# A change to a kernel

A Trainium2 kernel in Tile. Each change is traced through the code before it is run; then its result is given, and at the end why.

## The inputs

From the reference program:

~~~python
D_MODEL = 1024
BATCH = 1
SEQ = 512
DEPTH = 1
GMLP_WIDTH = 512
GMLP_GROUPS = 8
GMLP_HEAD = GMLP_WIDTH // GMLP_GROUPS
CHUNK = 128
S5_WIDTH = 256
S5_GROUP_CH = 16
S5_GROUPS = S5_WIDTH // S5_GROUP_CH
S5_STATE = 64
P_TOTAL = 2 * GMLP_WIDTH + S5_WIDTH + 2 * D_MODEL
N_EXPERTS = 16
CAPACITY_FACTOR = 2
EXPERT_FF = 2048
EPS = 1e-6
D_MIX = D_MODEL
D_LRU = D_MIX // 2
LRU_HEADS = 8
LRU_HEAD_DIM = D_LRU // LRU_HEADS
LRU_CONV = 4
LRU_C = 8.0
D_RET = D_MIX - D_LRU
RET_HEADS = 4
RET_HEAD_DIM = D_RET // RET_HEADS
RET_CHUNK = 128
ROPE_BASE = 10000.0
D_IN = 2 * D_LRU + 4 * D_RET
SPLITS = (D_LRU, 2 * D_LRU, 2 * D_LRU + D_RET, 2 * D_LRU + 2 * D_RET, 2 * D_LRU + 3 * D_RET)
D_FF = 3 * D_MODEL
FFN_CONV = 3
NORM_EPS = 1e-6
_drawn_inputs = setup_inputs
def setup_inputs(seed=0):
    out = dict(first_inputs(seed))
    for name, value in second_inputs(seed + 1).items():
        if name != "x":
            out[name + "_2"] = value
    return out
def setup_inputs(seed=0):
    import zlib
    import numpy as np
    out = dict(_drawn_inputs(seed))
    spreads = {}
    factors = {'b_gate': 5.367,
     'gmlp_ln_g': 4.205,
     'gmlp_ln_b': 3.741,
     's5_lam_re': 64.0,
     's5_b_re': 2.79,
     's5_b_im': 2.812,
     's5_c_im': 2.756,
     's5_b_glu': 8.0,
     'norm2_g': 2.862,
     'lru_gate_a_b_2': 29.639,
     'lru_gate_x_b_2': 8.0,
     'ret_norm_gain_2': 3.051,
     'ffn_conv_b_2': 4.537,
     'lru_norm_gain_2': 2.677}
    for name, (base, spread) in spreads.items():
        noise = np.random.default_rng([zlib.crc32(name.encode()), seed]).standard_normal(out[name].shape)
        drawn = base * np.exp(spread * noise) if base else spread * noise
        out[name] = __import__('jax').numpy.asarray(drawn.astype(out[name].dtype))
    for name, factor in factors.items():
        out[name] = (out[name] * factor).astype(out[name].dtype)
    return out
~~~

## The kernel

This version passes the check below. Parts that the changes do not touch are left out, as marked.

~~~python
import math
from contextlib import ExitStack
import numpy as np
import concourse.bass as bass
import concourse.tile as tile
from concourse import mybir
F32 = mybir.dt.float32
F32R = mybir.dt.float32r
I32 = mybir.dt.int32
AF = mybir.ActivationFunctionType
ALU = mybir.AluOpType
PSUM = bass.MemoryType.PSUM
P = 128
D = 1024
TOK = 512
NTT = TOK // P
KD = D // P
W2PI_INV = 1.0 / (2.0 * math.pi)
MAGIC = 12582912.0
def _split_const(v, bits, parts):
    out = []
    for _ in range(parts - 1):
# ... lines 23 to 25 left out
        out.append(h)
        v -= h
    out.append(float(np.float32(v)))
# ... lines 29 to 32 left out
class K:
# ... lines 34 to 42 left out
    def split(self, src, hi, lo, g=None):
        if g is None:
            self.nc.scalar.activation(hi, src, AF.Copy)
            self.nc.vector.tensor_tensor(lo, src, hi.bitcast(F32), op=ALU.subtract)
        else:
            self.nc.scalar.activation(hi, src, AF.Copy, scale=g)
            self.nc.vector.scalar_tensor_tensor(lo, src, g, hi.bitcast(F32), op0=ALU.mult, op1=ALU.subtract)
    def mm3(self, out, lh, ll, rh, rl, start, stop):
# ... lines 51 to 53 left out
        t.matmul(out, ll, rh, start=False, stop=stop)
    def cmul(self, eng, orr, oi, ar, ai, br, bi, t1, t2):
        eng.tensor_tensor(t1, ar, br, op=ALU.mult)
        eng.tensor_tensor(t2, ai, bi, op=ALU.mult)
        eng.tensor_tensor(orr, t1, t2, op=ALU.subtract)
        eng.tensor_tensor(t1, ar, bi, op=ALU.mult)
        eng.tensor_tensor(t2, ai, br, op=ALU.mult)
        eng.tensor_tensor(oi, t1, t2, op=ALU.add)
# ... lines 62 to 112 left out
    def s5_small(self, sp, tp, S):
# ... lines 114 to 117 left out
        sm = sp.tile([P, 14, 16], F32, name="s5sm")
# ... lines 119 to 126 left out
        sc = sp.tile([P, 2, 16], F32, name="s5sc")
# ... lines 128 to 146 left out
        tw = sp.tile([P, 2, 512], F32, name="s5tw")
        S["tw"] = tw
        tv = lambda q, m, c: tw[:, q, :m * c].rearrange("p (m c) -> p m c", m=m)
        pw = sp.tile([P, 2, 9, 16], F32, name="s5pw")
# ... lines 151 to 156 left out
        while m < 8:
# ... lines 158 to 162 left out
        self.s5_kc(sp, S, 0)
# ... lines 164 to 180 left out
        bb = sp.tile([P, 2, 16, 16], F32, name="s5bb")
        bf = lambda q: q[:, :, None].to_broadcast([P, 16, 16])
        self.cmul(v, bb[:, 0], bb[:, 1], bc[:, 0], bc[:, 1], bf(fr), bf(fi), tv(0, 16, 16), tv(1, 16, 16))
        bn = sp.tile([P, 16, 16], F32, name="s5bn")
# ... lines 185 to 187 left out
        w8 = sp.tile([P, 2, 16], F32, name="s5w8")
        w4 = sp.tile([P, 2, 16], F32, name="s5w4")
        self.cmul(v, w4[:, 0], w4[:, 1], c1, s1, c1, s1, t1, t2)
        self.cmul(v, w8[:, 0], w8[:, 1], w4[:, 0], w4[:, 1], w4[:, 0], w4[:, 1], t1, t2)
        self.cmul(v, w4[:, 0], w4[:, 1], w8[:, 0], w8[:, 1], w8[:, 0], w8[:, 1], t1, t2)
        renorm(w4[:, 0], w4[:, 1])
        R8 = sm[:, 12]
        v.tensor_tensor(R8, R1, R1, op=ALU.mult)
        v.tensor_tensor(R8, R8, R8, op=ALU.mult)
        v.tensor_tensor(R8, R8, R8, op=ALU.mult)
        S["w8"], S["R8"] = w4, R8
# ... lines 199 to 212 stand in the diff
            s = slice(8 * hf + 4 * d, 8 * hf + 4 * d + 4)
            st = 1 if d == 0 else -1
            gt1 = sp.tile([P, 4, 9, 16], F32, name="s5gt1")
            gt2 = sp.tile([P, 4, 9, 16], F32, name="s5gt2")
# ... lines 217 to 226 stand in the diff
        cb = lambda q: bb[:, q, s][:, :, None, :].to_broadcast([P, 4, 8, 16])
        self.cmul(eng, br[:, 0], br[:, 1], pb(0), pb(1), cb(0), cb(1), wt1, wt2)
        yield
        for q in range(2):
            pt = ps.tile([P, 4, P], F32, name="pt", tag="t")
            for j in range(4):
                nc.tensor.transpose(pt[:, j, :], br[:, q, j].rearrange("p t h -> p (t h)"), self.ident)
            nc.scalar.activation(S["bct"][:, hf, d, q], pt, AF.Copy)
        yield
    def s5_rot(self, S):
        v = self.nc.vector
        E, tw, dec = S["E"], S["tw"], S["dec"]
        v.tensor_copy(E[:, :, 0], S["w8"])
        tv = lambda q, m: tw[:, q, :m * 16].rearrange("p (m c) -> p m c", m=m)
        m = 1
        while m < 64:
            b = lambda q: E[:, q, m - 1:m].to_broadcast([P, m, 16])
            self.cmul(v, E[:, 0, m:2 * m], E[:, 1, m:2 * m],
                      E[:, 0, 0:m], E[:, 1, 0:m], b(0), b(1), tv(0, m), tv(1, m))
# ... lines 246 to 251 left out
    def s5_local(self, sp, ps, S, hf):
        nc = self.nc
        v = nc.vector
        gs = sp.tile([16, 2, 8, 8, 16], F32, name="s5gs", tag="gx")
        for d in range(2):
            pg = [ps.tile([P, 4, P], F32, name="pg%d" % q, tag="t") for q in range(2)]
            for j in range(4):
                a = 8 * hf + 4 * d + j
                for m, (bm, kk) in enumerate(((S["bb"][:, 0], S["kr"]), (S["bn"], S["ki"]))):
                    for g2 in range(2):
                        r = slice(g2 * 64, g2 * 64 + 64)
                        nc.tensor.matmul(pg[g2][0:16, j, :], bm[r, a, :], kk[r, a, d:d + 8, :],
                                         start=(m == 0), stop=(m == 1))
            for g2 in range(2):
                nc.scalar.activation(gs[:, d, g2::2].rearrange("p a t h -> p a (t h)"), pg[g2][0:16], AF.Copy)
            yield
        gc = slice(8 * hf, 8 * hf + 8)
        dsk = S["dsk"]
        eye = self.ident[0:16, None, 0:16].to_broadcast([16, 8, 16])
        v.tensor_tensor(dsk[:, gc], dsk[:, gc], eye, op=ALU.mult)
        v.tensor_tensor(gs[:, 0, :, 0, :], gs[:, 0, :, 0, :], gs[:, 1, :, 7, :], op=ALU.add)
        v.tensor_tensor(gs[:, 0, :, 0, :], gs[:, 0, :, 0, :], dsk[:, gc], op=ALU.add)
        for t in range(8):
            r = slice(16 * t, 16 * t + 16)
            nc.sync.dma_start(S["M"][r, gc, t:8, :], gs[:, 0, :, 0:8 - t, :])
            if t:
                nc.sync.dma_start(S["M"][r, gc, 0:t, :], gs[:, 1, :, 7 - t:7, :])
        yield
    def s5_run(self, sp, ps, S, s_c, yT, hf):
        nc = self.nc
        v = nc.vector
        U = sp.tile([P, 8, 64], F32, name="s5U", tag="br")
        pt = ps.tile([P, 8, 64], F32, name="pu", tag="t")
        for j in range(8):
            for th in range(2):
                nc.tensor.matmul(pt[th * 64:th * 64 + 64, j, :], s_c[:, 8 * hf + j].rearrange("c t h -> c (t h)"),
# ... lines 288 to 290 left out
        xr = sp.tile([P, 2, 2, 8, 64], F32, name="s5X", tag="gx")
        X, RT = xr[:, 0], xr[:, 1]
        T1, T2 = S["tw"][:, 0], S["tw"][:, 1]
        er = S["E"].rearrange("p q c a -> p q a c")
        r4 = lambda t: t.rearrange("p (a c) -> p a c", a=4)
        a1, a2, b1, b2 = r4(T1[:, :256]), r4(T1[:, 256:]), r4(T2[:, :256]), r4(T2[:, 256:])
        for d in range(2):
            V = []
            for q in range(2):
                pv = ps.tile([P, 4, 64], F32, name="pv", tag="t")
                for j in range(4):
                    for g2 in range(2):
                        r = slice(g2 * 64, g2 * 64 + 64)
                        nc.tensor.matmul(pv[r, j, :], S["bct"][:, hf, d, q, j, r], U[:, 2 * j + g2, :],
                                         start=True, stop=True)
                V.append(pv)
            yield
            s = slice(4 * d, 4 * d + 4)
            sa = slice(8 * hf + 4 * d, 8 * hf + 4 * d + 4)
            st = 1 if d == 0 else -1
            ec, es = er[:, 0, sa], er[:, 1, sa]
            v.tensor_tensor(a1, V[0][:, :, ::st], ec, op=ALU.mult)
            v.tensor_tensor(a2, V[1][:, :, ::st], es, op=ALU.mult)
            v.tensor_tensor(b1, V[1][:, :, ::st], ec, op=ALU.mult)
            v.tensor_tensor(b2, V[0][:, :, ::st], es, op=ALU.mult)
# ... lines 316 to 333 left out
        Y = sp.tile([P, 8, 4, 16], F32, name="s5Y", tag="s5gt1")
        pe = [ps.tile([P, 4, P], F32, name="py%d" % g2, tag="t") for g2 in range(2)]
        th_ = lambda t: t.rearrange("p t h -> p (t h)")
        for j in range(4):
            for g2 in range(2):
                r = slice(g2 * 64, g2 * 64 + 64)
                nc.tensor.matmul(pe[g2][r, j, :], U[:, 2 * j + g2, :], th_(S["M"][:, 8 * hf + 2 * j + g2]),
                                 start=True, stop=False)
            for n, (d, q) in enumerate(((0, 0), (0, 1), (1, 0), (1, 1))):
                a = 4 * d + j
                kk = S["kr"] if q == 0 else S["ki"]
                for g2 in range(2):
                    r = slice(g2 * 64, g2 * 64 + 64)
                    nc.tensor.matmul(pe[g2][r, j, :], RT[r, q, a, :], th_(kk[r, 8 * hf + a, 1 - d:9 - d, :]),
# ... lines 348 to 356 left out
        pr = slice(64 * hf, 64 * hf + 64)
        for hh in range(2):
            pt = ps.tile([P, 4, 2, 64], F32, name="pyt", tag="t")
            for j in range(4):
                nc.tensor.transpose(pt[0:64, j].rearrange("p a b -> p (a b)"),
                                    Y[:, 4 * hh + j].rearrange("p a h -> p (a h)"), self.ident)
            nc.scalar.activation(yv[pr, 4 * hh:4 * hh + 4], pt[0:64], AF.Gelu)
        yield
    def ring_tile(self, n=2048):
        p = self.rings[self.rn % len(self.rings)]
        self.rn += 1
        return p.tile([P, 2048], F32, name="wt%d" % self.rn, tag="w")[:, :n]
    def wload(self, src):
        a, b = [int(x) for x in src.shape[1:]]
# ... lines 371 to 379 stand in the diff
                sh = [int(x) for x in w.shape]
                m = int(np.prod(sh[1:]))
                hl = []
                for nm in ("wh", "wl"):
                    t = wp.tile([P, 512], F32R, name=nm, tag=nm, bufs=look + 1)[:, :m]
                    if len(sh) == 3:
                        t = t.rearrange("p (a b) -> p a b", a=sh[1])
                    hl.append(t)
                g = units[n][4] if len(units[n]) > 4 else None
                self.split(w, hl[0], hl[1], g)
                parts[n] = hl
        def start(n):
            if n < len(units) and units[n][0] is not None:
                units[n][0]()
        for n in range(load):
            start(n)
        for n in range(look):
            prep(n)
        for n, u in enumerate(units):
            start(n + load)
            prep(n + look)
            if u[2] is not None:
# ... lines 402 to 413 stand in the diff
    def block1(self):
        nc, i, tc = self.nc, self.i, self.tc
        v = nc.vector
        op = lambda st, name, bufs=1, **k: st.enter_context(tc.tile_pool(name=name, bufs=bufs, **k))
        stL, stR, stS, stM = ExitStack(), ExitStack(), ExitStack(), ExitStack()
        xp = self.xp
        wp = op(stL, "b1w")
        self.mp = op(stL, "b1m")
        tp = op(stL, "tmp", 2)
        psj = op(stL, "psj", 5, space=PSUM)
        pst = op(stL, "pst", 3, space=PSUM)
        ap = op(stR, "b1a", side="right")
        sp = op(stS, "s5", side="right")
        S = {}
# ... lines 428 to 437 stand in the diff
        S["bc"] = sp.tile([P, 4, 16, 16], F32, name="s5bc", tag="bc")
        nc.sync.dma_start(S["bc"], i["s5bc"].rearrange("p (a b c) -> p a b c", a=4, b=16))
        nc.sync.dma_start(self.ident, i["ident"])
        W = {}
        def ld(key, name, n, k):
            def f():
                W[key] = self.wload(i[name][n].rearrange("p (k n) -> p k n", k=k))
            return f
        ld("v0", "win", 1, 4)()
        x = xp.tile([P, NTT, D], F32, name="x0", tag="x")
        nc.sync.dma_start(x, i["x"].rearrange("(t p) d -> p t d", p=P))
        S["dsk"] = sp.tile([16, 16, 16], F32, name="s5dsk")
# ... lines 450 to 452 left out
        bs = ap.tile([P, 4, P], F32, name="bs")
        wgl = ap.tile([P, 2, 256], F32, name="wgl")
        self.s5_alloc(S)
        small = self.s5_small(sp, tp, S)
        next(small)
        xh = ap.tile([P, KD, TOK], F32R, name="xh")
        xl = ap.tile([P, KD, TOK], F32R, name="xl")
        pS = [(psj if j < 2 else pst).tile([P, 256], F32, name="ps%d" % j, tag="j" if j < 2 else "t") for j in range(4)]
# ... lines 461 to 467 stand in the diff
                for j in range(4):
                    self.mm3(pS[j], xh[:, k, j::4], xl[:, k, j::4], h, l, k == 0, k == KD - 1)
            def post():
                for j in range(4):
                    nc.scalar.activation(s_c[:, :, j, :], pS[j].rearrange("c (g h) -> c g h", g=16), AF.Copy)
            return (None, w, mm, post if k == KD - 1 else None)
        vu = xp.tile([P, 8, TOK], F32, name="vu", tag="x")
# ... lines 475 to 479 left out
        def v_unit(k):
            def mm(h, l):
                if k == 0:
                    pV.extend(psj.tile([P, 512], F32, name="pv%d" % t, tag="j") for t in range(NTT))
                for t in range(NTT):
                    ts = slice(t * P, (t + 1) * P)
                    self.mm3(pV[t], xh[:, k, ts], xl[:, k, ts], h, l, k == 0, k == KD - 1)
# ... lines 487 to 489 left out
            ldr = ld("v1", "win", 2, 4) if k == 4 else None
            return (ldr, lambda: W["v%d" % (k // 4)][:, k % 4], mm, post if k == KD - 1 else None)
        def cm_units(key, m, name, post, ldr=None, ps=None):
            box = []
            def unit(c):
                def mm(h, l):
                    if c == 0:
                        box.append(psj.tile([P, TOK], F32, name=name, tag="j"))
                    for k in range(4):
                        kk = 4 * c + k
                        self.mm3(box[0], h[:, k], l[:, k], xh[:, kk], xl[:, kk], kk == 0, kk == KD - 1)
                w = lambda: W[key][:, 4 * c:4 * c + 4, m * P:m * P + P]
                return (ldr if c == 0 else None, w, mm, (lambda: post(box[0])) if c else None)
            return [unit(0), unit(1)]
# ... lines 504 to 511 left out
        def bg_norm():
            for t in range(NTT):
                for hh in range(2):
                    junk = tp.tile([P, 512], F32, name="zz")
                    nc.scalar.activation(junk, x[:, t, hh * 512:hh * 512 + 512], AF.Square,
                                         accum_out=ss[:, t, hh:hh + 1])
# ... lines 518 to 520 left out
            self.rstd_v(tp, r1, s1, NTT, 1.0 / D, 1e-6, "r1")
            yield
            pb = pst.tile([P, TOK], F32, name="rb", tag="t")
# ... lines 524 to 550 left out
                v.tensor_scalar(s_c[:, :, j, :], s_c[:, :, j, :], rq[:, j:j + 1], None, op0=ALU.mult)
            yield
        yT = None
        def bg_early():
            yield from small
            tw = S["tw"]
            wt1 = tw[:, 0].rearrange("p (a t h) -> p a t h", a=4, t=8)
            wt2 = tw[:, 1].rearrange("p (a t h) -> p a t h", a=4, t=8)
# ... lines 559 to 578 stand in the diff
        units = [s_unit(k) for k in range(KD)] + [v_unit(k) for k in range(KD)]
        for m in range(4):
# ... lines 581 to 606 stand in the diff
                    nc.tensor.matmul(pz, wgl[:, k, m * P:(m + 1) * P], yT[:, k], start=(k == 0), stop=(k == 1))
                z = tp.tile([P, TOK], F32, name="zz")
                nc.scalar.activation(z, pz, AF.Sigmoid, bias=self.pc1[:, 24 + m:25 + m])
                yield
                v.tensor_tensor(z, z, yT[:, m], op=ALU.mult)
                self.split(z, bh[:, m], bl[:, m])
            for m in range(4):
                pz = pst.tile([P, NTT, P], F32, name="pz", tag="t")
                for n in range(NTT):
                    for g2 in range(2):
                        g = 2 * m + g2
                        nc.tensor.matmul(pz[g2 * 64:g2 * 64 + 64, n, :], vt[:, n, g * 64:g * 64 + 64], W["wsT"][:, g],
                                         start=True, stop=True)
                yield
                z = tp.tile([P, NTT, P], F32, name="zz")
                v.tensor_tensor(z, pz, bs[:, m][:, None, :].to_broadcast([P, NTT, P]), op=ALU.add)
# ... lines 623 to 649 stand in the diff
                    W["pup", ab] = pj
                def post(ab=ab):
# ... lines 652 to 666 stand in the diff
        self.route_tiles()
        xm = self.mp.tile([P, 6144], F32, name="xm", tag="m2")
        row16 = lambda q: xm[0:16, 4096 + 512 * q:4608 + 512 * q]
        wr = self.rp.tile([P, KD, 16], F32, name="wr")
        nc.gpsimd.dma_start(wr, i["wr"].rearrange("p (k e) -> p k e", k=KD))
        for k in range(KD):
            v.tensor_scalar(wr[:, k], wr[:, k], self.pc1[:, 32 + k:33 + k], None, op0=ALU.mult)
        r2 = self.r2
        ss = tp.tile([P, NTT, 2], F32, name="ss2")
        xT = [xm[:, D * t:D * t + D].rearrange("p (k t) -> p k t", k=KD) for t in range(NTT)]
# ... lines 677 to 682 left out
        def o_trans(nh, t):
            pt = pst.tile([P, 4, P], F32, name="pxt", tag="t")
# ... lines 685 to 687 left out
            nc.scalar.activation(xT[t][:, 4 * nh:4 * nh + 4], pt, AF.Copy)
        def o_unit(nh, tts, k, box):
            def mm(h, l):
                if k == 0:
                    for t in tts:
                        box[t] = psj.tile([P, 512], F32, name="po%d_%d" % (nh, t), tag="j")
                for t in tts:
                    ts = slice(t * P, (t + 1) * P)
                    self.mm3(box[t], mh[:, k, ts], ml[:, k, ts], h, l, k == 0, k == KD - 1)
# ... lines 697 to 699 left out
            ldr = ld("o%d%d" % (nh, k // 4), "wout", 2 * nh + k // 4, 4) if k % 4 == 0 and tts[0] == 0 else None
            return (ldr, lambda: W["o%d%d" % (nh, k // 4)][:, k % 4], mm, post if k == KD - 1 else None)
# ... lines 702 to 712 left out
        units = [o_unit(0, (0, 1, 2, 3), k, {}) if k == 0 else None for k in range(0)]
        b0, b1, b2 = {}, {}, {}
        units = [o_unit(0, (0, 1, 2, 3), k, b0) for k in range(KD)]
        units += [o_unit(1, (0, 1), k, b1) for k in range(KD)] + [o_unit(1, (2, 3), k, b2) for k in range(KD)]
        self.dense(units, wp, [bg_trans()])
# ... lines 718 to 721 left out
        self.rstd(tp, r2, sq, NTT, 1.0 / D, 1e-6, "r2")
        lg = pst.tile([P, NTT, 16], F32, name="plg", tag="t")
        for t in range(NTT):
            for k in range(KD):
                nc.tensor.matmul(lg[:, t], xT[t][:, k], wr[:, k], start=(k == 0), stop=(k == KD - 1))
# ... lines 727 to 739 left out
        pt = pst.tile([P, TOK], F32, name="psc", tag="t")
# ... lines 741 to 743 left out
        v.tensor_scalar(sd, sq, 1.0 / D, 1e-6, op0=ALU.mult, op1=ALU.add)
# ... lines 745 to 755 left out
        ps = pst.tile([P, NTT, 16], F32, name="psl", tag="t")
        for t in range(NTT):
            nc.tensor.transpose(ps[:, t], self.slotT[:, t * P:(t + 1) * P], self.ident[0:16, 0:16])
        v.tensor_copy(self.slot, ps)
        stL.close()
# ... lines 761 to 764 left out
        self.slot = p.tile([P, NTT, 16], F32, name="slot")
# ... lines 766 to 770 left out
    def moe(self, acc, pool, ps):
# ... lines 772 to 777 left out
        def scatter(e, y, oht):
            for t in range(NTT):
                pp = [ps.tile([P, 512], F32, name="psc%d_%d_%d" % (e, t, n), tag="s", bufs=2) for n in range(2)]
# ... lines 781 to 786 left out
        for e in range(16):
            if e % 2 == 0:
                oh = pool.tile([P, NTT, 2, 64], F32, name="oh%d" % e, tag="oh", bufs=2)
# ... lines 790 to 793 left out
                xs = pool.tile([P, KD, 2, 64], F32, name="xs%d" % e, tag="xs", bufs=2)
                for hh in range(2):
                    pt = ps.tile([P, 4, P], F32, name="pga%d_%d" % (e, hh), tag="t", bufs=1)
                    for k in range(4):
                        kk = 4 * hh + k
# ... lines 799 to 802 left out
                    g = self.pc1[:, 32 + 4 * hh:36 + 4 * hh][:, :, None].to_broadcast([P, 4, P])
                    v.tensor_tensor(xs[:, 4 * hh:4 * hh + 4].rearrange("p k q s -> p k (q s)"), pt, g, op=ALU.mult)
            pg = [ps.tile([P, 512], F32, name="pg%d_%d" % (e, j), tag="g%d" % j, bufs=1) for j in range(2)]
            pu = [ps.tile([P, 512], F32, name="pu%d_%d" % (e, j), tag="u%d" % j, bufs=1) for j in range(2)]
            for w, pp in ((i["w_gate"], pg), (i["w_up"], pu)):
                for k in range(KD):
                    wt = self.wload(w[e, k * P:(k + 1) * P, None, :])
                    for j in range(2):
                        for h in range(2):
                            c0 = 1024 * j + 512 * h
                            nc.tensor.matmul(pp[j][64 * h:64 * h + 64], xs[:, k, e % 2], wt[:, 0, c0:c0 + 512],
                                             start=(k == 0), stop=(k == KD - 1))
            pt = ps.tile([P, TOK], F32, name="pse%d" % e, tag="t", bufs=1)
            nc.tensor.matmul(pt, ident[0:16, e:e + 1].to_broadcast([16, P]), self.slotT, start=True, stop=True)
            oht = pool.tile([P, TOK], F32, name="oht%d" % e, tag="oht", bufs=2)
            v.tensor_scalar(oht, pt, iop, None, op0=ALU.is_equal)
            pt = ps.tile([P, 1], F32, name="pgt%d" % e, tag="t", bufs=1)
# ... lines 820 to 823 left out
            gt = pool.tile([P, 1], F32, name="gt%d" % e, tag="gt", bufs=2)
            v.tensor_copy(gt, pt)
            gT = pool.tile([P, 2, 4, P], F32, name="gT%d" % e, tag="gT", bufs=2)
            for j in range(2):
                sg = pool.tile([P, 512], F32, name="sg%d_%d" % (e, j), tag="sg", bufs=2)
                nc.scalar.activation(sg, pg[j], AF.Silu)
                v.tensor_tensor(sg, sg, pu[j], op=ALU.mult)
                pt = ps.tile([P, 4, P], F32, name="ptr%d_%d" % (e, j), tag="t", bufs=1)
# ... lines 832 to 834 left out
            pd = ps.tile([P, 512], F32, name="pd%d" % e, tag="t", bufs=1)
# ... lines 836 to 843 left out
            y = pool.tile([P, 512], F32, name="y%d" % e, tag="y", bufs=2)
            nc.scalar.activation(y, pd, AF.Copy, scale=gt)
# ... lines 846 to 869 left out
    def norm_T(self, src, tp, tw, ps, r, gcol, uh, ul):
        nc = self.nc
        for t in range(NTT):
            un = tw.tile([P, D], F32, name="un%d" % t, tag="un", bufs=1)
            nc.scalar.activation(un, src(t), AF.Copy, scale=r(t))
            ts = slice(t * P, t * P + P)
            for hh in range(2):
                pt = ps.tile([P, 4, P], F32, name="put%d_%d" % (t, hh), tag="t")
                for k in range(4):
                    nc.tensor.transpose(pt[:, k], un[:, (4 * hh + k) * P:(4 * hh + k + 1) * P], self.ident)
                g = self.pc2[:, gcol + 4 * hh:gcol + 4 * hh + 4][:, :, None].to_broadcast([P, 4, P])
                w = tp.tile([P, 4, P], F32, name="unw", tag="zz")
                nc.vector.tensor_tensor(w, pt, g, op=ALU.mult)
                ks = slice(4 * hh, 4 * hh + 4)
                self.split(w, uh[:, ks, ts], ul[:, ks, ts])
    def mixer2(self, acc, st):
        nc, i, tc = self.nc, self.i, self.tc
        v = nc.vector
        op = lambda name, bufs=1, **k: st.enter_context(tc.tile_pool(name=name, bufs=bufs, **k))
        ap = op("m2a")
        wp = op("m2w", 2)
        tp = op("m2t", 2)
        psj = op("m2j", 5, space=PSUM)
        pst = op("m2p", 3, space=PSUM)
        wtile = lambda nm, n: wp.tile([P, 1024], F32R, name=nm, tag=nm)[:, :n]
        fg = ap.tile([P, D], F32, name="fg", tag="bc")
# ... lines 896 to 898 left out
        h = self.xp.tile([P, NTT, D], F32, name="h", tag="x")
        uh = ap.tile([P, KD, TOK], F32R, name="uh", tag="uh")
        ul = ap.tile([P, KD, TOK], F32R, name="ul", tag="ul")
        for t in range(NTT):
            c = slice(t, t + 1)
            nc.scalar.activation(wtile("wh", D), acc[:, t], AF.Square, accum_out=ss[:, 0, c])
            v.tensor_tensor(acc[:, t], acc[:, t], fg, op=ALU.mult)
            nc.scalar.activation(wtile("wl", D), acc[:, t], AF.Square, accum_out=ss[:, 1, c])
            self.rstd(tp, r3[:, 0, c], ss[:, 0, c], 1, 1.0 / D, 1e-6, "r3a%d" % t)
            v.tensor_tensor(r3[:, 1, c], r3[:, 0, c], r3[:, 0, c], op=ALU.mult)
            v.tensor_tensor(r3[:, 1, c], r3[:, 1, c], ss[:, 1, c], op=ALU.mult)
            self.rstd(tp, r3[:, 2, c], r3[:, 1, c], 1, 1.0 / D, 1e-6, "r3b%d" % t)
            v.tensor_tensor(r3[:, 3, c], r3[:, 0, c], r3[:, 2, c], op=ALU.mult)
            v.tensor_scalar(h[:, t], acc[:, t], r3[:, 0, c], None, op0=ALU.mult)
        self.norm_T(lambda t: acc[:, t], tp, wp, pst, lambda t: r3[:, 3, t:t + 1], 0, uh, ul)
        self.dump("h0", h.rearrange("p a b -> p (a b)"))
        def cm_tile(w, sl, name):
            hh = wtile("wh", 1024).rearrange("p (k n) -> p k n", k=8)
            ll = wtile("wl", 1024).rearrange("p (k n) -> p k n", k=8)
            self.split(w[:, :, sl], hh, ll)
            pj = psj.tile([P, TOK], F32, name=name, tag="j")
            for k in range(KD):
                self.mm3(pj, hh[:, k], ll[:, k], uh[:, k], ul[:, k], k == 0, k == KD - 1)
# ... lines 922 to 927 left out
        for m in range(4):
# ... lines 929 to 937 left out
            pr = pst.tile([P, TOK], F32, name="plr%d" % m, tag="t")
            nc.tensor.matmul(pr, bd[:, 0, m], xc, start=True, stop=True)
            pi = pst.tile([P, TOK], F32, name="pli%d" % m, tag="t")
            nc.tensor.matmul(pi, bd[:, 1, m], xc, start=True, stop=True)
            T = tp.tile([P, TOK], F32, name="lT%d" % m, tag="lT")
# ... lines 943 to 958 left out
        sl = pst.tile([P, NTT], F32, name="psl2", tag="t")
        ysq = []
        for m in range(4):
# ... lines 962 to 967 left out
            q = tp.tile([P, TOK], F32, name="lsq%d" % m, tag="lsq", bufs=4)
            nc.scalar.activation(q, yl[:, m], AF.Square)
            ysq.append(q)
# ... lines 971 to 975 left out
        cr = ap.tile([P, D], F32, name="cr", tag="bc")
# ... lines 977 to 988 left out
        for n, nm in enumerate("qkvg"):
            wq = [self.wload(i["win2t"][2 * n + q].rearrange("p (k n) -> p k n", k=4)) for q in range(2)]
            pp = [psj.tile([P, 512], F32, name="p%s%d" % (nm, t), tag="j") for t in range(NTT)]
            for k in range(KD):
                hh, ll = wtile("wh", 512), wtile("wl", 512)
                self.split(wq[k // 4][:, k % 4], hh, ll)
                for t in range(NTT):
                    ts = slice(t * P, (t + 1) * P)
                    self.mm3(pp[t], uh[:, k, ts], ul[:, k, ts], hh, ll, k == 0, k == KD - 1)
            for t in range(NTT):
                ts = slice(t * P, (t + 1) * P)
                if nm in "qk":
# ... lines 1001 to 1015 left out
                    pt = pst.tile([P, 4, P], F32, name="pt%s%d" % (nm, t), tag="t")
# ... lines 1017 to 1026 left out
        S = None
        for t in range(NTT):
            ts = slice(t * P, (t + 1) * P)
            pS = pst.tile([P, 4, P], F32, name="pS%d" % t, tag="t")
# ... lines 1031 to 1040 left out
            if t < NTT - 1:
# ... lines 1042 to 1044 left out
                pK = pst.tile([P, 4, P], F32, name="pK%d" % t, tag="t")
                for hd in range(4):
                    nc.tensor.matmul(pK[:, hd], kr[:, t, hd * P:(hd + 1) * P], vz[:, hd], start=True, stop=True)
                Sn = tp.tile([P, 4, P], F32, name="S%d" % t, tag="lsq", bufs=4)
# ... lines 1049 to 1067 left out
        mh = ap.tile([P, KD, TOK], F32R, name="m2h", tag="uh")
        ml = ap.tile([P, KD, TOK], F32R, name="m2l", tag="ul")
        for m in range(4):
            g = pc[:, 48 + m:49 + m]
            nc.scalar.activation(mh[:, m], yl[:, m], AF.Copy, scale=g)
            v.scalar_tensor_tensor(ml[:, m], yl[:, m], g, mh[:, m].bitcast(F32), op0=ALU.mult, op1=ALU.subtract)
        for t in range(NTT):
            ts = slice(t * P, (t + 1) * P)
            pt = pst.tile([P, 4, P], F32, name="pyr%d" % t, tag="t")
            for hd in range(4):
                nc.tensor.transpose(pt[:, hd], yr[:, t, hd * P:(hd + 1) * P], self.ident)
            self.split(pt, mh[:, 4:8, ts], ml[:, 4:8, ts])
        for n in range(2):
            ns = slice(512 * n, 512 * n + 512)
            for half in range(2):
                wq = self.wload(i["wout2"][2 * half + n].rearrange("p (k n) -> p k n", k=4))
                pp = [psj.tile([P, 512], F32, name="pw%d%d%d" % (n, half, t), tag="j") for t in range(NTT)]
                for k in range(4):
                    hh, ll = wtile("wh", 512), wtile("wl", 512)
                    self.split(wq[:, k], hh, ll)
                    for t in range(NTT):
                        ts = slice(t * P, (t + 1) * P)
                        kk = 4 * half + k
                        self.mm3(pp[t], mh[:, kk, ts], ml[:, kk, ts], hh, ll, k == 0, k == 3)
# ... lines 1092 to 1099 left out
    def ffn2(self, h, st):
        nc, i, tc = self.nc, self.i, self.tc
        v = nc.vector
        op = lambda name, bufs=1, **k: st.enter_context(tc.tile_pool(name=name, bufs=bufs, **k))
        ap = op("f2a")
        wp = op("f2w", 3)
        tp = op("f2t", 2)
# ... lines 1107 to 1110 left out
        wtile = lambda nm, n: wp.tile([P, 1024], F32R, name=nm, tag=nm)[:, :n]
        og = ap.tile([P, D], F32, name="og")
        nc.gpsimd.dma_start(og, i["og"])
        uh = ap.tile([P, KD, TOK], F32R, name="u2h")
        ul = ap.tile([P, KD, TOK], F32R, name="u2l")
        ss = tp.tile([P, NTT], F32, name="ss5")
        r5 = tp.tile([P, NTT], F32, name="r5")
        for t in range(NTT):
            c = slice(t, t + 1)
            nc.scalar.activation(wtile("wh", D), h[:, t], AF.Square, accum_out=ss[:, c])
            self.rstd(tp, r5[:, c], ss[:, c], 1, 1.0 / D, 1e-6, "r5%d" % t)
        class JP:
            tile = staticmethod(lambda sh, dt, name, tag: psj.tile(sh, dt, name=name, tag="j"))
        self.norm_T(lambda t: h[:, t], tp, wp, JP, lambda t: r5[:, t:t + 1], 8, uh, ul)
        NG, FG = 4, 6
        for g in range(NG):
            gh = gp.tile([P, FG, TOK], F32R, name="gh%d" % g, tag="gh")
            gl = gp.tile([P, FG, TOK], F32R, name="gl%d" % g, tag="gl")
            for f in range(FG):
                ff = FG * g + f
                br = []
                W = self.wload(i["wffu"][ff].rearrange("p (k n) -> p k n", k=8))
                for b in range(2):
                    hh = wtile("wh", 1024).rearrange("p (k n) -> p k n", k=8)
                    ll = wtile("wl", 1024).rearrange("p (k n) -> p k n", k=8)
                    self.split(W[:, :, b * P:(b + 1) * P], hh, ll)
                    pj = psj.tile([P, TOK], F32, name="pf%d_%d" % (ff, b), tag="j")
                    for k in range(KD):
                        self.mm3(pj, hh[:, k], ll[:, k], uh[:, k], ul[:, k], k == 0, k == KD - 1)
                    c = 24 * b + ff
                    cw = lambda j: pc[:, 52 + 48 * j + c:53 + 48 * j + c]
                    xc = tp.tile([P, TOK], F32, name="fc%d_%d" % (ff, b), tag="fc%d" % b)
# ... lines 1143 to 1146 left out
                    br.append(xc)
                nc.scalar.activation(br[0], br[0], AF.Gelu_apprx_tanh)
                v.tensor_tensor(br[0], br[0], br[1], op=ALU.mult)
                self.split(br[0], gh[:, f], gl[:, f])
            for n in range(2):
                ns = slice(512 * n, 512 * n + 512)
                pp = [psd.tile([P, 512], F32, name="pdn%d_%d_%d" % (g, n, t), tag="d") for t in range(NTT)]
                for f in range(FG):
                    if f % 3 == 0:
                        W = self.wload(i["wffd"][g * 4 + 2 * n + f // 3].rearrange("p (k n) -> p k n", k=3))
                    hh, ll = wtile("wh", 512), wtile("wl", 512)
                    self.split(W[:, f % 3], hh, ll)
                    for t in range(NTT):
                        ts = slice(t * P, (t + 1) * P)
                        self.mm3(pp[t], gh[:, f, ts], gl[:, f, ts], hh, ll, f == 0, f == FG - 1)
# ... lines 1162 to 1165 left out
        for t in range(NTT):
            c = slice(t, t + 1)
            nc.scalar.activation(wtile("wh", D), h[:, t], AF.Square, accum_out=ss[:, c])
            self.rstd(tp, r6[:, c], ss[:, c], 1, 1.0 / D, 1e-6, "r6%d" % t)
            v.scalar_tensor_tensor(h[:, t], h[:, t], r6[:, c], og, op0=ALU.mult, op1=ALU.mult)
            nc.sync.dma_start(self.out[t * P:(t + 1) * P], h[:, t])
    def run(self):
        tc = self.tc
        st = ExitStack()
# ... lines 1175 to 1181 stand in the diff
        with tc.manual_schedule():
# ... lines 1183 to 1189 stand in the diff
                mo = op(s3, "moe")
                ps = op(s3, "psm", 1, space=PSUM)
                self.moe(acc, mo, ps)
                self.dump("x1", acc.rearrange("p a b -> p (a b)"))
        self.rings = [ring1]
        self.post_consts(op(st, "pcp"))
        with ExitStack() as s4:
            h = self.mixer2(acc, s4)
        with ExitStack() as s5:
            self.ffn2(h, s5)
        st.close()
def layout(inp):
# ... lines 1202 to 1207 left out
    o["xT"] = c(x.T)
# ... lines 1209 to 1214 left out
    o["win"] = c(np.stack([flat(b) for b in blocks]))
    perm = np.arange(256).reshape(8, 2, 16).transpose(1, 0, 2).reshape(256)
    o["wglu"] = flat(kp(a["s5_w_glu"][0][perm][:, perm]))
    bg = a["s5_b_glu"][0][perm].reshape(2, P).T
# ... lines 1219 to 1223 left out
    o["pc1"] = c(np.concatenate([col(a["norm1_g"][0]), col(a["b_gate"][0]), bg, np.zeros((P, 6), np.float32),
# ... lines 1225 to 1229 left out
    def st(m):
# ... lines 1231 to 1233 left out
    ld = np.broadcast_to(a["s5_log_dt"][0][:, :, None], (2, 16, 64))
    o["s5par"] = c(np.concatenate([st(a["s5_lam_re"][0]), st(a["s5_lam_im"][0]), st(ld)], 1))
    o["s5bc"] = flat(np.stack([st(a["s5_b_re"][0]), st(a["s5_b_im"][0]),
                               st(a["s5_c_re"][0].transpose(0, 1, 3, 2)), st(a["s5_c_im"][0].transpose(0, 1, 3, 2))], 1))
# ... lines 1238 to 1249 left out
    for q, nm in enumerate(("lru_gate_a_w_2", "lru_gate_x_w_2")):
# ... lines 1251 to 1282 left out
def kernel(**inputs):
    import concourse.bacc as bacc
    from concourse.bass_utils import run_bass_kernel_spmd
# ... lines 1286 to 1291 left out
    out = nc.dram_tensor("out_0", (TOK, D), F32, kind="ExternalOutput").ap()
# ... lines 1293 to 1295 left out
    return r.results[0]["out_0"].reshape(1, TOK, D)
~~~

## The check

Each version is built for the chip and then run in the instruction-level simulator with its race detector on. The run must end, and the outputs must be finite and agree with the reference within bounds. A version can fail by a data race, a semaphore race, a deadlock, NaN or inf, wrong values, a read of memory that it has not written, or a refusal by the build. The simulator fills memory that was never written with NaN and refuses most reads of bytes that still belong to an earlier tile. Tile gives a tile its slot at its first write; tiles of one tag take their slots in the order in which the code first writes them, while other ready work may be reordered; a deadlock over slots is found when the kernel is built. The race detector takes semaphore waits and drains, with what follows from them, as order. Queue order serves between TensorE's matmuls and transposes, except in the row-tile case below; on another engine it does not order a compute instruction's write after an earlier compute instruction's read, whatever the distance. It also counts as data races, when nothing orders them, two engines on one PSUM bank and 32-partition quadrant, reads included; two matmuls from different row tiles of one tiling mode into one bank and quadrant; and two Pool instructions in which different Q7 cores both read or both write the same 16 partitions, the cores being counted from each operand's start partition. A wait on an engine's compute instruction covers its earlier compute instructions. Most reads of SBUF or PSUM bytes last written under another tensor's name are refused, padding included.

## Change 1, to the kernel above

~~~diff
--- before.py
+++ after.py
@@ -199,14 +199,15 @@
         yield
     def s5_alloc(self, S):
         m0 = self.mp.tile([P, 4096], F32, name="s5m0", tag="m0")
-        m1 = self.mp.tile([P, 4096], F32, name="s5m1", tag="m1")
         m2 = self.mp.tile([P, 6144], F32, name="s5m2", tag="m2")
         S["bct"] = m0.rearrange("p (f d q a s) -> p f d q a s", f=2, d=2, q=2, a=4)
-        S["E"] = m1[:, 0:2048].rearrange("p (q c a) -> p q c a", q=2, c=64)
-        S["M"] = m1[:, 2048:4096].rearrange("p (g t h) -> p g t h", g=16, t=8)
         S["kr"] = m2[:, 0:2304].rearrange("p (a k h) -> p a k h", a=16, k=9)
         S["ki"] = m2[:, 2304:4608].rearrange("p (a k h) -> p a k h", a=16, k=9)
         S["dec"] = m2[:, 4608:5632].rearrange("p (a c) -> p a c", a=16)
+    def s5_alloc1(self, S):
+        m1 = self.mp.tile([P, 4096], F32, name="s5m1", tag="m1")
+        S["E"] = m1[:, 0:2048].rearrange("p (q c a) -> p q c a", q=2, c=64)
+        S["M"] = m1[:, 2048:4096].rearrange("p (g t h) -> p g t h", g=16, t=8)
     def s5_kc(self, sp, S, hf):
         g = self.nc.gpsimd
         for d in range(2):
@@ -217,10 +218,10 @@
             pb = lambda q: S["pw"][:, q, ::st, s].rearrange("p k a -> p a k")[:, :, :, None].to_broadcast([P, 4, 9, 16])
             cb = lambda q: S["bc"][:, 2 + q, s][:, :, None, :].to_broadcast([P, 4, 9, 16])
             self.cmul(g, S["kr"][:, s], S["ki"][:, s], pb(0), pb(1), cb(0), cb(1), gt1, gt2)
-    def s5_bc(self, sp, ps, S, hf, d, eng, wt1, wt2):
+    def s5_bc(self, sp, ps, S, hf, d, eng, wt1, wt2, tag="br"):
         nc = self.nc
         s = slice(8 * hf + 4 * d, 8 * hf + 4 * d + 4)
-        br = sp.tile([P, 2, 4, 8, 16], F32, name="s5br", tag="br", bufs=1)
+        br = sp.tile([P, 2, 4, 8, 16], F32, name="s5br", tag=tag, bufs=1)
         pw, bb = S["pw"], S["bb"]
         pk = (lambda q: pw[:, q, 7::-1, s]) if d == 0 else (lambda q: pw[:, q, 0:8, s])
         pb = lambda q: pk(q).rearrange("p k a -> p a k")[:, :, :, None].to_broadcast([P, 4, 8, 16])
@@ -371,9 +372,11 @@
         t = self.ring_tile(a * b).rearrange("p (a b) -> p a b", a=a)
         self.nc.sync.dma_start(t, src)
         return t
-    def dense(self, units, wp, bg=(), look=3, load=8):
+    def dense(self, units, wp, bg=(), look=3, load=6, rate=1.0):
         parts = {}
         bg = list(bg)
+        credit = 0.0
+        self.bgdone = []
         def prep(n):
             if n < len(units) and units[n][1] is not None:
                 w = units[n][1]()
@@ -402,12 +405,15 @@
                 u[2](*parts.pop(n, (None, None)))
             if u[3] is not None:
                 u[3]()
-            while bg:
+            credit += rate
+            while bg and credit >= 1.0:
                 try:
                     next(bg[0])
-                    break
+                    credit -= 1.0
                 except StopIteration:
                     bg.pop(0)
+                    self.bgdone.append(n)
+        print("bg left", len(bg), self.bgdone)
         for g in bg:
             for _ in g:
                 pass
@@ -428,10 +434,10 @@
         S["par"] = sp.tile([P, 48], F32, name="s5par")
         nc.sync.dma_start(S["par"], i["s5par"])
         nc.sync.dma_start(self.pc1, i["pc1"])
-        xT = [self.ring_tile().rearrange("p (k t) -> p k t", k=4) for q in range(2)]
+        xT = self.mp.tile([P, 4096], F32, name="xT", tag="m1").rearrange("p (q k t) -> p q k t", q=2, k=4)
         ws = self.ring_tile().rearrange("p (k n) -> p k n", k=8)
         for q in range(4):
-            nc.sync.dma_start(xT[q // 2][:, 2 * (q % 2):2 * (q % 2) + 2],
+            nc.sync.dma_start(xT[:, q // 2, 2 * (q % 2):2 * (q % 2) + 2],
                               i["xT"][256 * q:256 * q + 256].rearrange("(k p) t -> p k t", p=P))
             nc.sync.dma_start(ws[:, 2 * q:2 * q + 2],
                               i["win"][0][:, 512 * q:512 * q + 512].rearrange("p (k n) -> p k n", k=2))
@@ -461,7 +467,7 @@
         s_c = sp.tile([P, 16, 4, 16], F32, name="s_c")
         def s_unit(k):
             def w():
-                xk = xT[k // 4][:, k % 4]
+                xk = xT[:, k // 4, k % 4]
                 self.split(xk, xh[:, k], xl[:, k], self.pc1[:, k:k + 1])
                 return ws[:, k]
             def mm(h, l):
@@ -559,20 +565,21 @@
             yield from bg_norm()
             self.s5_kc(sp, S, 1)
             yield from self.s5_bc(sp, pst, S, 0, 0, v, wt1, wt2)
+            gt = [sp.tile([P, 4, 8, 16], F32, name="s5gw%d" % q, tag="s5gt%d" % (q + 1)) for q in range(2)]
+            b10 = self.s5_bc(sp, pst, S, 1, 0, nc.gpsimd, *gt, tag="br2")
+            next(b10)
             yield from self.s5_bc(sp, pst, S, 0, 1, v, wt1, wt2)
+            self.s5_alloc1(S)
             yield from self.s5_local(sp, pst, S, 0)
+            yield from b10
+            b11 = self.s5_bc(sp, pst, S, 1, 1, nc.gpsimd, *gt, tag="br2")
+            next(b11)
             yield from self.s5_rot(S)
+            yield from self.s5_local(sp, pst, S, 1)
+            yield from b11
         def bg_mid():
             nonlocal yT
             yield from bg_ln()
-            gt = [sp.tile([P, 4, 8, 16], F32, name="s5gw%d" % q, tag="s5gt%d" % (q + 1)) for q in range(2)]
-            b10 = self.s5_bc(sp, pst, S, 1, 0, nc.gpsimd, *gt)
-            next(b10)
-            yield from self.s5_local(sp, pst, S, 1)
-            yield from b10
-            b11 = self.s5_bc(sp, pst, S, 1, 1, nc.gpsimd, *gt)
-            next(b11)
-            yield from b11
             yT = sp.tile([P, 2, TOK], F32, name="s5yT", tag="bc")
             yield from self.s5_run(sp, pst, S, s_c, yT, 0)
             yield from self.s5_run(sp, pst, S, s_c, yT, 1)
@@ -581,26 +588,23 @@
             units += cm_units("u%d" % (m // 2), m % 2, "pu%d" % m, u_post(m),
                               ld("u%d" % (m // 2), "win", 3 + m // 2, 8) if m % 2 == 0 else None)
         gts = {}
-        gpool = [tp]
         def g_post(m, ab):
             def f(pj):
-                gt = gpool[0].tile([P, TOK], F32, name="gt%d_%d" % (m, ab), tag="gt", bufs=2 if gpool[0] is tp else 6)
+                gt = tp.tile([P, TOK], F32, name="gt%d_%d" % (m, ab), tag="gt", bufs=6)
                 v.tensor_tensor(gt, pj, rb, op=ALU.mult)
                 nc.scalar.activation(gt, gt, AF.Sigmoid, bias=self.pc1[:, 8 + 8 * ab + m:9 + 8 * ab + m])
                 gts[m, ab] = gt
             return f
-        def g_units(m):
+        def g_units(q, ab):
             out = []
-            for ab in range(2):
-                key = "g%d%d" % (m // 2, ab)
-                out += cm_units(key, m % 2, "pg%d_%d" % (m, ab), g_post(m, ab),
-                                ld(key, "win", 5 + 2 * (m // 2) + ab, 8) if m % 2 == 0 else None)
+            for m in (2 * q, 2 * q + 1):
+                out += cm_units("g%d%d" % (q, ab), m % 2, "pg%d_%d" % (m, ab), g_post(m, ab),
+                                ld("g%d%d" % (q, ab), "win", 5 + 2 * q + ab, 8) if m % 2 == 0 else None)
             return out
-        units += g_units(0)
-        self.dense(units, wp, [bg_early(), bg_mid()])
-        ab_ = self.mp.tile([P, 12, TOK], F32R, name="abhl", tag="m2")
-        ah, al, bh, bl = ab_[:, 0:4], ab_[:, 4:8], ab_[:, 8:10], ab_[:, 10:12]
+        B = {}
         def bg_branch():
+            ab_ = self.mp.tile([P, 12, TOK], F32R, name="abhl", tag="m2")
+            ah, al, bh, bl = ab_[:, 0:4], ab_[:, 4:8], ab_[:, 8:10], ab_[:, 10:12]
             for m in range(2):
                 pz = pst.tile([P, TOK], F32, name="pgl", tag="t")
                 for k in range(2):
@@ -623,27 +627,20 @@
                 zf = z.rearrange("p a b -> p (a b)")
                 v.tensor_tensor(zf, zf, ut[:, m], op=ALU.mult)
                 self.split(zf, ah[:, m], al[:, m])
+            B["a"], B["b"] = (ah, al), (bh, bl)
+            B["x"] = xp.tile([P, NTT, D], F32, name="x1", tag="x")
+            nc.gpsimd.dma_start(B["x"], i["x"].rearrange("(t p) d -> p t d", p=P))
+            B["mh"] = self.mp.tile([P, KD, TOK], F32R, name="mh", tag="m0")
+            B["ml"] = self.mp.tile([P, KD, TOK], F32R, name="ml", tag="m1")
             yield
-        br = bg_branch()
-        next(br)
-        next(br)
-        next(br)
-        stS.close()
-        mid = op(stM, "mid", side="right")
-        gpool[0] = mid
-        self.dense(g_units(1), wp, [br])
-        x = xp.tile([P, NTT, D], F32, name="x1", tag="x")
-        self.x = x
-        nc.gpsimd.dma_start(x, i["x"].rearrange("(t p) d -> p t d", p=P))
-        mh = self.mp.tile([P, KD, TOK], F32R, name="mh", tag="m0")
-        ml = self.mp.tile([P, KD, TOK], F32R, name="ml", tag="m1")
         def up_units(m):
             ms = slice((m % 2) * P, (m % 2) * P + P)
             out = []
-            for ab, (nk, hh, ll) in enumerate(((4, ah, al), (2, bh, bl))):
+            for ab, nk in enumerate((4, 2)):
                 def w(ab=ab):
                     return W["ab%d" % (m // 2)][:, 0:4, ms] if ab == 0 else W["ab%d" % (m // 2)][:, 4:6, ms]
-                def mm(h, l, nk=nk, hh=hh, ll=ll, ab=ab):
+                def mm(h, l, nk=nk, ab=ab):
+                    hh, ll = B["ab"[ab]]
                     pj = psj.tile([P, TOK], F32, name="pup%d_%d" % (m, ab), tag="j")
                     for k in range(nk):
                         self.mm3(pj, h[:, k], l[:, k], hh[:, k], ll[:, k], k == 0, k == nk - 1)
@@ -652,15 +649,21 @@
                     v.tensor_tensor(gts[m, ab], gts[m, ab], W["pup", ab], op=ALU.mult)
                     if ab:
                         v.tensor_tensor(gts[m, 0], gts[m, 0], gts[m, 1], op=ALU.add)
-                        self.split(gts[m, 0], mh[:, m], ml[:, m])
+                        self.split(gts[m, 0], B["mh"][:, m], B["ml"][:, m])
                 ldr = ld("ab%d" % (m // 2), "wup", m // 2, 6) if ab == 0 and m % 2 == 0 else None
                 out.append((ldr, w, mm, post))
             return out
-        units = up_units(0) + up_units(1)
-        for m in range(2, 8, 2):
-            units += g_units(m) + g_units(m + 1) + up_units(m) + up_units(m + 1)
-        self.dense(units, wp)
-        stM.close()
+        units += g_units(0, 0) + g_units(0, 1) + g_units(1, 0)
+        for q in range(4):
+            units += up_units(2 * q) + up_units(2 * q + 1)
+            if q < 3:
+                units += g_units(q + 1, 1)
+            if q < 2:
+                units += g_units(q + 2, 0)
+        self.dense(units, wp, [bg_early(), bg_mid(), bg_branch()], rate=1.8)
+        self.x = x = B["x"]
+        mh, ml = B["mh"], B["ml"]
+        stS.close()
         stR.close()
         self.rp = op(self.stR2, "rp", side="right")
         self.ring2 = op(self.stR2, "ring2", 9, side="right")
@@ -1175,7 +1178,7 @@
         op = lambda s, name, bufs=1, **k: s.enter_context(tc.tile_pool(name=name, bufs=bufs, **k))
         self.cp = op(st, "cp")
         self.xp = op(st, "xp")
-        ring1 = op(st, "ring1", 3)
+        ring1 = op(st, "ring1", 2)
         self.rings, self.rn = [ring1], 0
         self.consts()
         self.stR2 = ExitStack()
@@ -1183,7 +1186,7 @@
             self.block1()
         with self.stR2 as s2:
             ring3 = op(s2, "ring3", 3, side="right")
-            self.rings, self.rn = [ring1] * 3 + [self.ring2] * 9 + [ring3] * 3, 0
+            self.rings, self.rn = [ring1] * 2 + [self.ring2] * 9 + [ring3] * 3, 0
             self.accp = op(st, "accp")
             acc = self.accp.tile([P, NTT, D], F32, name="acc", tag="acc")
             with ExitStack() as s3:
~~~

### Trace

1. The hunks, in order.
- `s5_alloc` splits. m0 and m2 stay, and m1 (E, M) moves to `s5_alloc1`.
- `s5_bc` gets a tag argument, so "br2" is new in `sp`.
- `dense`: load 8 becomes 6, `rate` and credit pace the background, and a print is added.
- `xT` leaves two ring tiles for one `mp` tile, tag m1. `s_unit` indexes it.
- `bg_early` takes both hf=1 `s5_bc` calls and `s5_local(...,1)`. `bg_mid` loses them.
- gt tiles live in `tp` with bufs=6. `g_units(q, ab)` covers two m of one ab.
- `ab_`, x1, mh and ml are made inside `bg_branch` and passed through `B`.
- One `dense` holds all units at rate 1.8. `stS` closes later, and pool "mid" is gone.
- ring1 goes from 3 to 2 slots, and the ring list from 15 to 14 entries.

2. Ring slots under `manual_schedule`. Unit numbers: s 0-7, v 8-15, u 16-23, g00 24-27, g01 28-31, g10 32-35, up 36-39, g11 40-43, g20 44-47, up 48-51, g21 52-55, g30 56-59, up 60-63, g31 64-67, up 68-71. Loaders stand at 12, 16, 20 and so on to 68, every four. A loader at L is issued by `start(n + load)` at n = L-6, when `prep` has reached L-4. Its slot belongs to the tile two loads back, last read by unit L-5 or earlier.
- First: v1 (12) replaces ws, whose last split is prep(7). prep(8) has already been issued.
- Middle: ab0 (36) replaces g01, units 28-31, and prep(32) is issued.
- Last: ab3 (68) replaces g30, units 56-59, and prep(64) is issued.
No load waits on a later reader.

3. The second `dense` (o units), still on ring1. o00 and o01 start at once, over g31 and ab3, both fully read. o10 (unit 8) starts at n=2, after prep(4), and replaces o00, read by units 0-3. o11 (12) starts at n=6, after prep(8), and replaces o01, read by 4-7. Units 16-23 load nothing. This closes.

4. Later ring use. In MoE, ring1 takes 2 entries of 14, matching its 2 slots. In `mixer2`, `wq` holds two tiles, which fits. `ffn2` holds one at a time. The loads in lines 922 to 937 are left out.

5. Tag m1: could M or E be written in code before the last xT read? prep(7) is issued in iteration n=4, before that iteration's background. Credits give 1, 3, 5 and 7 steps by the end of n=0..3. The M DMAs come after the rest of `small`, `bg_norm`, two yields for each of two `s5_bc`, and two in `s5_local`. That makes step 9 at the earliest if `small` and `bg_norm` give only two yields together. Both show one yield. M therefore follows prep(7). M rows are covered by `t:8` and `0:t`, and E by `s5_rot`.

6. Tags m0, m2 and x. `ab_` is first written in `bg_branch`, after both `s5_run` calls read kr and ki. mh and ml are first written by the split at unit 37, after bct, E and M are finished if the generator has ended. x1's DMA follows the last `ut[:, m]` read. In code order the old owners are finished.

7. gt slots. (0,0), (1,0), (0,1), (1,1), (2,0) and (3,0) make six live. Units 36-39 consume the first four, then g11 and g20 take four. The same holds for q=1 and q=2. The live count never exceeds 6.

8. The hf=1 chunks. b10 writes `br` under "br2" on gpsimd with gw0 and gw1, while the Vector chunk uses tag "br" and tw. The buffers are disjoint. kr and ki for hf=1 come from `s5_kc(sp, S, 1)` earlier. `gx` passes gs(0), gs(1), xr in order, and Y takes "s5gt1" after b11. All operands are SBUF, legal for gpsimd, which the Trainium skill's PSUM page bars only from PSUM. The transposes of b10 still go to a `pst` tile, drained by ScalarE.

9. PSUM in the first units. pS[2] and pS[3] hold two of the three "t" slots until the post at n=7. Could `s5_local`, which needs two "t" tiles at once, come first? Twelve steps run by the end of n=6. With s yields left in `small` and b in `bg_norm`, the first `pg` pair comes at step s+b+5. It is safe if s+b is at least 8. Most yields are in omitted lines (116 to 180, 518 to 550), so this stays open. The passing order needed only 3.

10. Consumers of foreground results. `bg_ln` presumably reads v results, written by the post at n=15, and by the end of n=14 about 27 steps have run. `bg_early` shows 2+2+3+1+3+1 = 12 yields plus `small`, `bg_norm` and `s5_rot`, so about 15 more are needed from lines left out. The s_c scaling stands in the generator that ends before `yT = None`. Whether that is `bg_norm` or `bg_ln` is not printed.

11. The other end of the pace. Unit 36's mm evaluates `B["ab"[ab]]`, which exists only once `bg_branch` has reached its last chunk. 36 × 1.8 gives 64 steps by then. The visible yields include 12 early, the two runs with at least three each, and seven in the branch. The hidden ones must stay under roughly 35. The old order had room for a drain and this one does not, so the rate of 1.8 looks fitted to both limits.

12. Space, printed bytes per partition at the block1 peak: xp 16384, ring1 16384, mp 57344, wp 16384, tp 4096+12288, ap 36864, sp about 40000 with br2. The sum is about 199744. The Trainium skill's SBUF page gives about 208 KiB usable, 212992. wsT, rb and the constants are unprinted. The net change against the passing kernel is ring -8192, gt +8192 and br2 +4096, so +4096. About 13 KiB remains for the unprinted tiles, likely about 8 KiB of them. Unproven but probable.

13. Closing order and names. `stS` closes before `stR`, both on the right side, in stack order. `stM` is left unopened and harmless. `self.x = x = B["x"]` rebinds x after every generator has ended.

14. Weighing. Ring, gt, m0, m1, m2 and x orders all close by count. What stays open is pacing: a PSUM slot deadlock before n=7, `bg_ln` ahead of n=15, or `B` still empty at unit 36, each resting on omitted yields. The riskiest new access is `hh, ll = B["ab"[ab]]`, closed only if `rate=1.8` exhausts the generators. No printed line shows a fault, so the forecast leans to a pass, with a slot deadlock the next candidate.

Verdict before the run: it passes the check (chance of passing: 60 in 100).

### Result

The version passed the check.

## Why change 1 passed

A near version deadlocked:

~~~text
DeadlockException: Deadlock detected!
Tile wt10_1512 (needed by I-1513, InstDMACopy from kernel.py::373) is waiting for a slot of tag 'w' of pool 'ring1' (bufs=2); all of that tag's slots are held by wt8_1338, wt9_1436.
If the tiles on a line above must be live at the same time, raise bufs= for their tag or give some of them another tag.
  line 1295, in kernel: with tile.TileContext(nc) as tc:
~~~

From that version to this one:

~~~diff
--- before.py
+++ after.py
@@ -596,10 +596,9 @@
                 gts[m, ab] = gt
             return f
-        def g_units(m):
+        def g_units(q, ab):
             out = []
-            for ab in range(2):
-                key = "g%d%d" % (m // 2, ab)
-                out += cm_units(key, m % 2, "pg%d_%d" % (m, ab), g_post(m, ab),
-                                ld(key, "win", 5 + 2 * (m // 2) + ab, 8) if m % 2 == 0 else None)
+            for m in (2 * q, 2 * q + 1):
+                out += cm_units("g%d%d" % (q, ab), m % 2, "pg%d_%d" % (m, ab), g_post(m, ab),
+                                ld("g%d%d" % (q, ab), "win", 5 + 2 * q + ab, 8) if m % 2 == 0 else None)
             return out
         B = {}
@@ -655,9 +654,11 @@
                 out.append((ldr, w, mm, post))
             return out
-        units += g_units(0) + g_units(1) + g_units(2)
-        for m in range(8):
-            units += up_units(m)
-            if m + 3 < 8:
-                units += g_units(m + 3)
+        units += g_units(0, 0) + g_units(0, 1) + g_units(1, 0)
+        for q in range(4):
+            units += up_units(2 * q) + up_units(2 * q + 1)
+            if q < 3:
+                units += g_units(q + 1, 1)
+            if q < 2:
+                units += g_units(q + 2, 0)
         self.dense(units, wp, [bg_early(), bg_mid(), bg_branch()], rate=1.8)
         self.x = x = B["x"]
~~~

The easiest place to break was ring1, cut to two slots. The rule comes from the code and the message: a `ring_tile` load can take a slot only when one of the tiles that hold the ring's slots has no reader still waiting behind that load.

The line that holds it is `for m in (2 * q, 2 * q + 1):` in `g_units(q, ab)`, with `up_units(2 * q) + up_units(2 * q + 1)`. All four units of a weight tile run together, and loads stand every four units. At the load for unit L, `prep` has reached L-4, while the old tile's last unit is L-5.

The near version runs g(0), g(1), g(2), then `up_units(0)`, then g(3). Counting `ring_tile` calls from ws gives wt8 = g10, wt9 = g11, wt10 = ab0. g10 serves units 32, 33, 38 and 39, g11 serves 34, 35, 40 and 41, and ab0 is first needed at unit 36. Three tiles must be live in two slots. The message says exactly this: `wt10_1512` waits, slots held by `wt8_1338` and `wt9_1436`. Units 38 to 41, which would free them, stand behind unit 36, which reads wt10. That build produced no program.

On a chip. No chip run of this version is shown, and a pass in the simulator leaves that open.

The trace in hindsight. The forecast was right. Step 2 decided it: its walk over loads and `prep` is the property that the near version lacks.

Step 2 has one false detail: "ab3 (68) replaces g30, units 56-59". The loads run g30 at 56, ab2 at 60, g31 at 64, ab3 at 68, so ab3 replaces ab2, units 60-63. `prep(64)` is already issued, so the closure stands.

Step 7 is also false in one detail: "The same holds for q=1 and q=2". At q=2 only g31 follows the up units, so two gt tiles are taken and four are live. The bound of 6 stands.

Steps 9, 10 and 11 left the pacing open on left-out yields; their credit counts (12, 27, 64) recount correctly. Step 11's "roughly 35" is loose: 64 steps less the 25 yields it lists leave 39 for all the others. The pass settles all three for this build, and settles the space doubt of step 12, whose "likely about 8 KiB" was a guess. Step 10's "presumably" was a guess too. Step 14 named `B` as the riskiest access; the run only shows that it was filled in time.

To carry over. When a weight ring loses slots or units are reordered, list for each load the units that read each tile, and check that the tile whose slot it takes has its last reader issued before anything that needs the new tile.
